# A change to a kernel

A Trainium2 kernel in raw Bass. Each change is traced through the code before it is run; then its result is given, and at the end why.

## The inputs

From the reference program:

~~~python
D_MODEL = 1024
BATCH = 1
SEQ = 256
DEPTH = 2
N_MIXERS = 3
D_PLE = 256
NORM_EPS = 1e-6
Q_BLOCK = 128
NEG_INF = -1e30
MLA_HEADS = 16
MLA_Q_RANK = 384
MLA_KV_RANK = 256
MLA_NOPE = 64
MLA_ROPE = 32
MLA_V = 64
ROPE_THETA = 10000.0
DIL_PATTERNS = ((128, 1), (512, 4), (2048, 16))
DIL_GROUPS = len(DIL_PATTERNS)
DIL_HEADS = 16
DIL_HEAD_DIM = 64
REL_BUCKETS = 32
REL_MAX_DIST = 2048
FOX_HEADS = 16
FOX_HEAD_DIM = 64
D_FF = -(-8 * D_MODEL // (3 * 256)) * 256
HEAD_DIM = 64
N_MIX_HEADS = D_MODEL // HEAD_DIM
CONV_WIDTH = D_MODEL // 4
CONV_GROUPS = CONV_WIDTH // HEAD_DIM
RET_HEADS = (N_MIX_HEADS - CONV_GROUPS) // 2
MOBA_HEADS = N_MIX_HEADS - CONV_GROUPS - RET_HEADS
RET_WIDTH = RET_HEADS * HEAD_DIM
MOBA_WIDTH = MOBA_HEADS * HEAD_DIM
IN_COLS = 4 * RET_WIDTH + 3 * MOBA_WIDTH + 3 * CONV_WIDTH
CONV_K = 3
RET_CHUNK = 128
MOBA_BLOCK = 256
MOBA_TOPK = 3
MOBA_Q_CHUNK = 16
REL_MAX_DIST_2 = 128
ROPE_BASE = 10000.0
DN_ALPHA = (2.0 * DEPTH) ** 0.25
def setup_inputs(seed=0):
    out = dict(first_inputs(seed))
    for name, value in second_inputs(seed + 1).items():
        if name != "x":
            out[name + "_2"] = value
    return out
def setup_inputs(seed=0):
    import zlib
    import numpy as np
    out = dict(_drawn_inputs(seed))
    spreads = {}
    factors = {'rel_bias_2': 4.709}
    for name, (base, spread) in spreads.items():
        noise = np.random.default_rng([zlib.crc32(name.encode()), seed]).standard_normal(out[name].shape)
        drawn = base * np.exp(spread * noise) if base else spread * noise
        out[name] = jnp.asarray(drawn.astype(out[name].dtype))
    for name, factor in factors.items():
        out[name] = (out[name] * factor).astype(out[name].dtype)
    return out
~~~

## The kernel

This version passes the check below. Parts that the changes do not touch are left out, as marked.

~~~python
from contextlib import ExitStack, contextmanager
import math
import numpy as np
import concourse.bass as bass
from concourse import mybir
F32 = mybir.dt.float32
F32R = mybir.dt.float32r
I32 = mybir.dt.int32
BF16 = mybir.dt.bfloat16
ALU = mybir.AluOpType
ACT = mybir.ActivationFunctionType
AX = mybir.AxisListType
P = 128
SEQ = 256
TB = SEQ // P
D = 1024
KT = D // P
D_FF = 2816
FT = D_FF // P
BANK = 512
W = 2048
SLOTS = 6
GROUP = 6
LEAD = 4
HOLD = 3
LANES = 3
MLA_Q, MLA_KV, NOPE, ROPE, MLA_V = 384, 256, 64, 32, 64
MLA_A = MLA_Q + MLA_KV + ROPE
MLA_HD = NOPE + ROPE
MLA_GROUP = 4
MLA_STEPS = 16 // MLA_GROUP
DIL = ((128, 1), (512, 4), (2048, 16))
NG = len(DIL)
PAIRS = 8
HD = 64
RH = 6
RW = RH * HD
BUCKETS = 32
CAUSAL_W = P + 2 * P
SPAN = 3 * P
NEG = -1e30
RMS_EPS, LN_EPS = 1e-6, 1e-5
# ... lines 43 to 45 left out
PROJ_N, FFN_OUT_N = KT // 2, FT // 2
# ... lines 47 to 60 left out
CHUNKS = sum(n * len(ws) for _, n, ws in STAGES)
C_MLA_A = 0
PIECES = tuple((0, kt * BANK, BANK, kt) for kt in range(4)) + tuple((1, kt * BANK, BANK, kt) for kt in range(4)) + (
    (2, 0, 4 * (MLA_A - BANK), 0), (2, 4 * (MLA_A - BANK), 4 * (MLA_A - BANK), 4))
# ... lines 65 to 70 stand in the diff
C_L2 = C_TAIL1 + TAIL1
C_L3 = C_L2 + len(MIX2_WIDTHS) + TAIL2
FIRST = (C_TAIL0, C_TAIL1, C_L2 + len(MIX2_WIDTHS), C_L3 + len(MIX2_WIDTHS))
C_WO = FIRST
C_IN = tuple(c + PROJ_N for c in FIRST)
C_OUT = tuple(c + FT for c in C_IN)
# ... lines 77 to 83 stand in the diff
TURN_HALVES = tuple((n + 3) // 4 for n in TURN_TILES)
TURN_BANKS = tuple(TB * n for n in TURN_HALVES)
BANKS_BEFORE = tuple(sum(TURN_BANKS[:t]) for t in range(len(TURN_TILES)))
TURN_AT = {T_MLA_C: (0, 1, 2, 7), T_PLE0: (2, 3, 4, 5), T_FFN0: (7, 0, 1, 2), T_DIL: (0, 1, 2, 3), T_FFN1: (5, 6, 7, 2),
# ... lines 88 to 91 left out
PAIRS_AT = ((4, 5), (6, 7), (2, 3))
# ... lines 93 to 99 left out
PAIRED = tuple(FT - BEGUN[t] for t in T_FFN)
# ... lines 101 to 103 left out
GAINED = (T_MLA, T_MLA_C, T_FFN0, T_DIL, T_FFN1)
# ... lines 105 to 108 left out
def turn_parts(t, tb):
    for k in range(TURN_HALVES[t]):
        b = tb * TURN_HALVES[t] + k
        yield b, turn_at(t)[b], range(4 * k, min(4 * k + 4, TURN_TILES[t]))
# ... lines 113 to 116 left out
def rows_before(t):
# ... lines 118 to 124 stand in the diff
    bias_tiles = nc.dram_tensor("bias_tiles", [heads_all, P, 2 * P], F32, kind="Internal").ap()
    ctx = ExitStack()
    with ctx:
        def sb(name, shape, dt=F32, at=ctx):
            return at.enter_context(nc.sbuf_tensor(name, shape, dt))
        def sem(name):
            return ctx.enter_context(nc.semaphore(name))
        with ExitStack() as part:
            raw = sb("raw", [P, SLOTS, W], F32, part)
        w_lo = sb("w_lo", [P, SLOTS, W], F32R)
        w_hi = sb("w_hi", [P, SLOTS, W], F32R)
        h = sb("h", [P, TB, D])
        t1 = sb("t1", [P, TB, D])
        xt_both = sb("xt_both", [P, 2, KT, SEQ], F32R)
        xt_hi, xt_lo = xt_both[:, 0], xt_both[:, 1]
        ot_hi = sb("ot_hi", [P, KT, SEQ], F32R)
        ot_lo = sb("ot_lo", [P, KT, SEQ], F32R)
        p_raw = sb("p_raw", [P, 2, 2, SEQ])
        gbuf = sb("gbuf", [P, 2, D])
        ident = sb("ident", [P, P])
        mask = sb("mask", [P, CAUSAL_W])
        gains = sb("gains", [P, len(GAINED), KT])
        fconv = sb("fconv", [P, 2, FT, 3])
        mconv = sb("mconv", [P, 2, 2, 3])
        rcos = sb("rcos", [P, TB, HD // 2])
        rsin = sb("rsin", [P, TB, HD // 2])
        pos_i = sb("pos_i", [P, TB], I32)
        pos_f = sb("pos_f", [P, TB])
        inv_f = sb("inv_f", [P, ROPE // 2])
        cos_p = sb("cos_p", [P, TB, ROPE // 2])
        sin_p = sb("sin_p", [P, TB, ROPE // 2])
        stat = sb("stat", [P, 3 * TB])
        bn6 = sb("bn6", [P, TB, 2, 6])
        mv = sb("mv", [P, TB, 2])
        var = sb("var", [P, 2 * RH])
        rstd = sb("rstd", [P, 2 * RH])
        newton = sb("newton", [P, 2 * RH])
        nhalf = sb("nhalf", [P, 2 * RH])
# ... lines 163 to 175 left out
        with ExitStack() as part:
# ... lines 177 to 179 left out
            a_rows = sb("a_rows", [P, TB, MLA_A], F32, part)
            k_rot = sb("k_rot", [P, TB, ROPE], F32, part)
# ... lines 182 to 199 left out
        with ExitStack() as part:
# ... lines 201 to 204 left out
            mqk = sb("mqk", [P, RH // 2, 2, SEQ], F32, part)
# ... lines 206 to 211 stand in the diff
        cv = lanes[:, :, :, :].rearrange("p a l t -> p (a l t)")[:, 0:4 * SEQ].rearrange("p (b f t) -> p b f t", b=2, f=2)
        def by_head(a, k):
            return a.rearrange("p (h k) -> p h k", k=k)
        psum = ctx.enter_context(nc.psum_tensor("psum", [P, 8, BANK], F32))
        flat = psum[:, :, :].rearrange("p b n -> p (b n)")
        logits = psum[:, 2:2 + RH, 0:CAUSAL_W]
        near, far = slice(0, P), slice(P, CAUSAL_W)
        ret_stats = psum[:, 2, RW:RW + 6 * RH].rearrange("p (k n) -> p k n", n=2 * RH)
# ... lines 220 to 225 stand in the diff
        landed = [sem(f"landed{s}") for s in range(SLOTS)]
        piece_in = [sem(f"piece{k}_in") for k in range(len(PIECES))]
        piece_hi = sem("piece_hi")
        piece_lo = sem("piece_lo")
# ... lines 230 to 232 left out
        chunk_used = sem("chunk_used")
# ... lines 234 to 239 stand in the diff
        bias_src_in = sem("bias_src_in")
# ... lines 241 to 254 left out
        r_ready = sem("r_ready")
        r_turned = sem("r_turned")
        ra_ready = sem("ra_ready")
# ... lines 258 to 261 left out
        h_squared = sem("h_squared")
# ... lines 263 to 270 left out
        a_copied = sem("a_copied")
        ang_ready = sem("ang_ready")
        sincos = sem("sincos")
# ... lines 274 to 331 left out
        dve_step = sem("dve_step")
# ... lines 333 to 335 left out
        def _(sp):
            def load_x(tb):
                sp.dma_start(h[:, tb, :], x[tb * P:(tb + 1) * P, :]).then_inc(x_in[tb], 16)
            def stream(name, i, u, c):
                width = STAGE_WIDTHS[name][u]
                off = sum(STAGE_WIDTHS[name][:u])
                if c >= SLOTS:
                    sp.wait_ge(chunk_used, c - SLOTS + 1)
                src = weights[name][i, :, off:off + width]
                sp.dma_start(raw[:, c % SLOTS, 0:width], src).then_inc(landed[c % SLOTS], 16)
# ... lines 346 to 368 stand in the diff
                    for u in range(len(widths)):
                        if c == C_ROWS:
                            sp.wait_ge(brow_out, NG + 1)
                            for g in range(NG + 1):
# ... lines 373 to 379 stand in the diff
                    cols = slice(half * BANK, (half + 1) * BANK)
                    sp.wait_ge(rows_ready, rows_of(len(TURN_TILES), tb, half))
                    sp.dma_start(out[tb * P:(tb + 1) * P, cols], h[:, tb, cols]).then_inc(stored, 16)
            sp.wait_ge(stored, 16 * 2 * TB)
        @block.gpsimd
        def _(pool):
            for k, (c, at, n, _) in enumerate(PIECES):
                cols = slice(at, at + n)
                pool.wait_ge(piece_hi, k + 1)
                nc.gpsimd.tensor_tensor(w_lo[:, c, cols], raw[:, c, cols], w_hi[:, c, cols].bitcast(F32),
                                        ALU.subtract).then_inc(piece_lo, 1)
            for c in range(C_MLA, CHUNKS):
                s, width = c % SLOTS, WIDTHS[c]
                pool.wait_ge(hi_split, c + 1 - C_MLA)
                nc.gpsimd.tensor_tensor(w_lo[:, s, 0:width], raw[:, s, 0:width], w_hi[:, s, 0:width].bitcast(F32),
                                        ALU.subtract).then_inc(lo_split, 1)
        @block.tensor
        def _(pe):
            def mm(dst, lhsT, rhs, start, stop):
                return nc.tensor.matmul(dst, lhsT, rhs, start=start, stop=stop)
            def split_x(dst, x_hi, x_lo, hi, lo, start, stop):
                mm(dst, x_hi, hi, start, False)
                mm(dst, x_hi, lo, False, False)
                return mm(dst, x_lo, hi, False, stop)
# ... lines 404 to 407 left out
            def chunk(c, cols):
                if c >= C_MLA:
                    pe.wait_ge(lo_split, c + 1 - C_MLA)
                s = c % SLOTS
                n = W // cols
                return (w_hi[:, s, 0:n * cols].rearrange("p (k n) -> p k n", n=cols),
                        w_lo[:, s, 0:n * cols].rearrange("p (k n) -> p k n", n=cols))
            def arrive(t, tb, kt):
                if t is not None and kt % 4 == 0:
                    pe.wait_ge(xt_ready, BANKS_BEFORE[t] + tb * TURN_HALVES[t] + kt // 4 + 1)
            def rows_product(c, cols, kts, lhs, banks, first, last, t=None):
                hi, lo = chunk(c, cols)
# ... lines 420 to 436 left out
            def begin_tiles(t, c, then):
                held = BEGUN[t]
                def part(k, hi, lo, tb):
                    tok = slice(tb * P, (tb + 1) * P)
                    firsts, bank = ROWS_AT[t][0], ROWS_AT[t][tb][k]
                    if tb == 1 and bank in firsts:
                        pe.wait_ge(rows_copied, TB * BEGUN_BEFORE[t] + firsts.index(bank) + 1)
                    for kt in range(KT):
                        arrive(t, tb, kt)
                        ins = split_x(psum[:, bank, 0:2 * P], xt_hi[:, kt, tok], xt_lo[:, kt, tok],
                                      hi[:, kt, :], lo[:, kt, :], kt == 0, kt == KT - 1)
                    ins.then_inc(chunk_used if tb == 1 else rows_made, 1)
                views = []
                for k in range(held):
                    if k == held - 1:
                        turn_block(t, 1)
                    views.append(chunk(c + k, 2 * P))
                    part(k, *views[k], 0)
                def turn_back(k):
                    pe.wait_ge(rows_copied, TB * BEGUN_BEFORE[t] + held + k + 1)
                    for half in range(2):
                        for tb in range(TB):
                            at = half * SEQ + tb * P
                            ins = nc.tensor.transpose(psum[:, TURNED_AT[t][k], at:at + P],
                                                      first_rows[:, k, tb, half * P:(half + 1) * P], ident[:, :])
                    ins.then_inc(rows_turned, 1)
                for k in range(held):
                    part(k, *views[k], 1)
                    if k > 0:
                        turn_back(k - 1)
                then()
                turn_back(held - 1)
# ... lines 469 to 530 left out
            def wide_end(c, n, lhs, at, then, late, down=False, ready=lambda k: None):
# ... lines 532 to 541 left out
                for k, view in enumerate(views):
# ... lines 543 to 549 left out
                    ins.then_inc(chunk_used, 1)
            def turn_block(t, tb, src=h):
                turn_tiles(t, tb, src, True)
            def turn_tiles(t, tb, src, wait=False):
                for k, (b, bank, kts) in enumerate(turn_parts(t, tb)):
                    if wait:
                        pe.wait_ge(rows_ready, rows_of(t, tb, k))
                    for n, kt in enumerate(kts):
                        ins = nc.tensor.transpose(psum[:, bank, n * P:(n + 1) * P], src[:, tb, kt * P:(kt + 1) * P], ident[:, :])
                    ins.then_inc(turned, 1)
            def turn_r(count, t):
                pe.wait_ge(r_ready, count)
                for tb in range(TB):
                    ins = mm(psum[:, R_AT[t], tb * P:(tb + 1) * P], rstd[:, tb:tb + 1].to_broadcast([P, P]), ident[:, :], True, True)
                ins.then_inc(r_turned, 1)
            xt = (xt_hi, xt_lo)
            def ffn(l):
                t = T_FFN[l]
                held = BEGUN[t]
                def hidden_tile(u):
                    k = u - held
                    if k > 0:
                        pe.wait_ge(hidden_ready, l * FT + (1, held)[k - 1] if k < LANES else l * FT + u - LANES + 1)
# ... lines 573 to 579 stand in the diff
                    hidden_tile(u)
                for m in range(FFN_OUT_N - HOLD):
# ... lines 582 to 589 left out
            def wo_part(l, m):
                hi, lo = chunk(C_WO[l] + m, D)
                return lambda tb, midway=None: wide_block(tb, m, hi, lo, PROJ_N, ot, y_at("wo", l), False, midway)
            def ple(l, t, then):
# ... lines 594 to 599 left out
                gate3 = chunk(C_GATE[l] + 3, D)
                wide_block(0, 3, *gate3, PROJ_N, xt, gate_at).then_inc(gate0_ready, 1)
                pe.wait_ge(p_ready, l + 1)
                proj = chunk(C_PROJ[l], D)
                wide_block(0, 0, *proj, 1, ot, proj_at).then_inc(y0_ready, 1)
# ... lines 605 to 632 stand in the diff
            pe.wait_ge(a_copied, 1)
            turn_tiles(T_MLA_C, 0, a_rows)
# ... lines 635 to 637 left out
            pe.wait_ge(a_copied, TB)
# ... lines 639 to 811 left out
            def d_step(pair):
# ... lines 813 to 818 left out
                d_turn(pair, 1)
# ... lines 820 to 826 stand in the diff
            for pair in range(PAIRS - 1):
                d_step(pair)
            last = PAIRS - 1
            d_scores(last, 1)
            pe.wait_ge(d_ready, 2)
            pe.wait_ge(d_maxed, 4 * last + 1)
            wide_chunk(C_WO[1], 0, PROJ_N, ot, y_at("wo", 1), second=lambda: pe.wait_ge(d_maxed, 4 * last + 2))
# ... lines 834 to 844 left out
            wo1(1).then_inc(chunk_used, 1)
            wo2(1).then_inc(chunk_used, 1)
            turn_block(T_FFN1, 0)
            wo3(1).then_inc(chunk_used, 1)
            ffn(1)
            ple(1, T_PLE1, T_MIX2)
            for l in (2, 3):
# ... lines 852 to 856 left out
                def mix_part(k, hi, lo, tb):
                    b, half = divmod(k, 2)
                    arrive(t, tb, 4 * half)
                    tok = slice(tb * P, (tb + 1) * P)
# ... lines 861 to 945 left out
        def _(act):
# ... lines 947 to 956 left out
            def turn_hi_block(t, dst, tb):
                tok = slice(tb * P, (tb + 1) * P)
                for b, at, kts in turn_parts(t, tb):
                    act.wait_ge(turned, BANKS_BEFORE[t] + b + 1)
                    for n, kt in enumerate(kts):
                        src = psum[:, at, n * P:(n + 1) * P]
                        if t in GAINED:
                            ins = nc.scalar.activation(dst[:, kt, tok], src, ACT.Copy, scale=table_of(gains, GAINED, t, kt))
                    if t not in GAINED:
                        ins = nc.scalar.activation(dst[:, kts.start:kts.stop, tok],
                                                   psum[:, at, 0:len(kts) * P].rearrange("p (k t) -> p k t", t=P), ACT.Copy)
                    ins.then_inc(turned_hi, 1)
# ... lines 969 to 971 left out
            def h_squares(tb):
                squares(tb, h[:, tb, :], 2 * TB + tb).then_inc(h_squared, 1)
# ... lines 974 to 997 left out
            def copy_rows(t, tb, ks):
                for k in ks:
                    if tb == 0:
                        act.wait_ge(rows_made, BEGUN_BEFORE[t] + k + 1)
                    else:
                        act.wait_ge(chunk_used, FIRST_OF[t] + k + 1)
                    nc.scalar.activation(first_rows[:, k, tb, :], psum[:, ROWS_AT[t][tb][k], 0:2 * P],
                                         ACT.Copy).then_inc(rows_copied, 1)
            def load_gain(row, slot):
                act.dma_start(gbuf[:, slot, :], gain_rows[row:row + 1, :].to_broadcast([P, D])).then_inc(g_in[slot], 16)
            def ffn(l):
# ... lines 1009 to 1011 left out
                for u in range(FT):
                    if u >= held:
                        k = (u - held) % LANES
                        first = PAIRS_AT[k][0]
                        act.wait_ge(chunk_used, C_IN[l] + u + 1)
                        nc.scalar.activation(rest[:, k], psum[:, first:first + 2, SEQ:2 * SEQ], ACT.Copy).then_inc(rest_ready, 1)
# ... lines 1018 to 1020 left out
                    if u + 2 < BEGUN[T_FFN[l]]:
# ... lines 1022 to 1027 stand in the diff
                for m in range(1, FFN_OUT_N - 1):
                    ahead(C_OUT[l] + m, LEAD)
                last = C_OUT[l] + FFN_OUT_N - 1
                if l < 2:
                    border((T_PLE0, T_PLE1)[l], ("out", l), last, False)
# ... lines 1033 to 1038 left out
            def ple(l, then):
                for m in range(PROJ_N - 1):
                    ahead(C_GATE[l] + m, LEAD)
                for tb in range(TB):
                    if tb == 0:
                        act.wait_ge(gate0_ready, l + 1)
                    else:
                        ahead(C_GATE[l] + PROJ_N - 1, LEAD)
                        act.wait_ge(chunk_used, C_PROJ[l])
                    nc.scalar.activation(t1[:, tb, :], flat[:, 2 * tb * BANK:(2 * tb + 2) * BANK],
                                         ACT.Sigmoid).then_inc(sig_ready, 1)
                border(then, None, C_PROJ[l], then == T_DIL)
            pieces = [0]
            def hi_piece(count=1):
                for k in range(pieces[0], pieces[0] + count):
                    c, at, n, _ = PIECES[k]
# ... lines 1055 to 1069 stand in the diff
            ahead(C_MLA, 2)
            def a_squares(tb):
                act.wait_ge(a_copied, tb + 1)
                nc.scalar.activation(unused[tb][:, 0:MLA_Q], a_rows[:, tb, 0:MLA_Q], ACT.Square, scale=MLA_Q ** -0.5,
                                     accum_out=stat[:, tb:tb + 1])
                nc.scalar.activation(unused[tb][:, MLA_Q:MLA_Q + MLA_KV], a_rows[:, tb, MLA_Q:MLA_Q + MLA_KV],
                                     ACT.Square, scale=MLA_KV ** -0.5,
                                     accum_out=stat[:, TB + tb:TB + tb + 1]).then_inc(squared, 1)
# ... lines 1078 to 1091 stand in the diff
                turn_hi_block(T_MLA_C, xt_hi, tb)
            a_squares(1)
            def bias_copy(g):
                n, (bank, at) = 16 if g < NG else RH, BIAS_AT[g]
                act.wait_ge(bias_made, g + 1)
                nc.scalar.activation(brow[at:at + n, g, :], psum[at:at + n, bank, 0:SPAN], ACT.Copy).then_inc(brow_out, 1)
# ... lines 1098 to 1100 left out
            def mla_heads(at):
                c = C_MLA + 3 * at
                if at == 0:
                    ahead(c)
                    act.wait_ge(ra_ready, 1)
# ... lines 1106 to 1111 left out
                act.wait_ge(chunk_used, c + 1)
# ... lines 1113 to 1119 left out
                for tb in range(TB):
                    ins = nc.scalar.activation(k_rows[:, tb, :, 0:NOPE],
                                               psum[:, 5, tb * gk:(tb + 1) * gk].rearrange("p (h d) -> p h d", d=NOPE), ACT.Copy,
                                               scale=rstd[:, 6 + tb:7 + tb])
# ... lines 1124 to 1246 left out
            for u in range(6):
# ... lines 1248 to 1254 stand in the diff
            last = PAIRS - 1
            d_exp(last, 0)
            ahead(C_WO[1])
            d_exp(last, 1)
            d_pcopy(last, 0)
            d_out(last - 1)
# ... lines 1261 to 1270 left out
            for l in (2, 3):
# ... lines 1272 to 1278 left out
                for b in range(3):
# ... lines 1280 to 1283 left out
                    for tb in range(TB):
                        src = psum[:, b % 2 + 2 * tb, :]
# ... lines 1286 to 1335 left out
        def _(dve):
            v = nc.vector
            steps = [0, None, 0]
            def step(ins):
                steps[0] += 1
                ins.then_inc(dve_step, 1)
                dve.wait_ge(dve_step, steps[0] if steps[1] is None else steps[0] + steps[1] * steps[2])
# ... lines 1343 to 1371 left out
            def rsqrt_of(src, eps):
                rounds = [of_col(k) for k in src]
                for k in src:
                    ins = v.tensor_scalar(var[:, k:k + 1], src[k], eps, None, ALU.add)
                step(ins)
# ... lines 1377 to 1383 stand in the diff
            def rms_r():
                rms_rs[0] += 1
                dve.wait_ge(h_squared, TB * rms_rs[0])
                rsqrt_of({k: stat[:, 2 * TB + k:2 * TB + k + 1] for k in range(TB)}, RMS_EPS).then_inc(r_ready, 1)
# ... lines 1388 to 1390 left out
            def y_ready(y, tb):
                if tb == 0:
                    dve.wait_ge(y0_ready, YS.index(y) + 1)
                else:
                    dve.wait_ge(chunk_used, y_chunk(*y) + 1)
            def add_rms_y(y, slot, load, t):
                dve.wait_ge(g_in[slot], 16 * load)
                for tb in range(TB):
                    y_ready(y, tb)
                    rows = y_rows(y, tb)
                    def gain(half):
                        cols = slice(half * BANK, (half + 1) * BANK)
# ... lines 1403 to 1412 left out
                    for half in range(2):
                        cols = slice(half * BANK, (half + 1) * BANK)
# ... lines 1415 to 1417 left out
            def turn_lo_block(t, hi, lo, tb, hi_here=False):
                tok = slice(tb * P, (tb + 1) * P)
                for b, at, kts in turn_parts(t, tb):
                    if hi_here:
                        dve.wait_ge(turned, BANKS_BEFORE[t] + b + 1)
                        for n, kt in enumerate(kts):
                            ins = v.tensor_scalar(hi[:, kt, tok], psum[:, at, n * P:(n + 1) * P],
                                                  table_of(gains, GAINED, t, kt), None, ALU.mult)
                        ins.then_inc(turned_hi, 1)
                    dve.wait_ge(turned_hi, BANKS_BEFORE[t] + b + 1)
                    tiles = lambda a: a[:, kts.start:kts.stop, tok]
                    wide = lambda a: a[:, 0:len(kts) * P].rearrange("p (k t) -> p k t", t=P)
                    if t in GAINED:
                        for n, kt in enumerate(kts):
                            ins = v.scalar_tensor_tensor(lo[:, kt, tok], psum[:, at, n * P:(n + 1) * P],
                                                         table_of(gains, GAINED, t, kt),
                                                         hi[:, kt, tok].bitcast(F32), ALU.mult, ALU.subtract)
                    else:
                        ins = v.tensor_tensor(tiles(lo), wide(psum[:, at, :]), tiles(hi).bitcast(F32), ALU.subtract)
                    ins.then_inc(xt_ready, 1)
# ... lines 1438 to 1440 left out
            def ffn(l):
                t = T_FFN[l]
                held = BEGUN[t]
                def tile(u, i):
# ... lines 1445 to 1458 left out
                    else:
# ... lines 1460 to 1464 left out
                        v.scalar_tensor_tensor(s[:, 2:], g[:, 0:SEQ - 2], cw[0], s[:, 2:], ALU.mult,
                                               ALU.add).then_inc(conv_ready, 1)
                    dve.wait_ge(gate_ready, l * FT + j + 1)
                    hi = ht_hi[:, j, :] if i is None else ht_hi[:, bass.ds(j, 1), :].rearrange("p a t -> p (a t)")
                    lo = ht_lo[:, j, :] if i is None else ht_lo[:, bass.ds(j, 1), :].rearrange("p a t -> p (a t)")
                    step(v.tensor_tensor(up, up, gate[:, u % LANES, :], ALU.mult))
                    step(v.tensor_copy(hi, up))
                    v.tensor_tensor(lo, up, hi.bitcast(F32), ALU.subtract).then_inc(hidden_ready, 1)
                full = PAIRED[l] // LANES
                for u in range(held):
                    tile(u, None)
                with loop(full, LANES * (4 if l < 2 else 5)) as i:
                    for u in range(held, held + LANES):
                        tile(u, i)
# ... lines 1479 to 1484 stand in the diff
                for tb in range(TB):
                    dve.wait_ge(sig_ready, TB * l + tb + 1)
                    y_ready(("proj", l), tb)
                    rows = flat[:, (4 + 2 * tb) * BANK:(6 + 2 * tb) * BANK]
                    for half in range(2):
                        cols = slice(half * BANK, (half + 1) * BANK)
                        step(v.tensor_tensor(rows[:, cols], rows[:, cols], t1[:, tb, cols], ALU.mult))
                        v.tensor_tensor(h[:, tb, cols], rows[:, cols], h[:, tb, cols], ALU.add).then_inc(rows_ready, 1)
                    turn_lo_block(then, xt_hi, xt_lo, tb)
            def layer_norm(y, load, t=None):
                for tb in range(TB):
                    rows = y_rows(y, tb)
                    for half in range(2):
# ... lines 1498 to 1501 left out
                        cols = slice(half * BANK, (half + 1) * BANK)
# ... lines 1503 to 1514 left out
                    for half in range(2):
                        cols = slice(half * BANK, (half + 1) * BANK)
                        v.scalar_tensor_tensor(h[:, tb, cols], rows[:, cols], rstd[:, tb:tb + 1], gbuf[:, 1, cols],
                                               ALU.mult, ALU.add).then_inc(rows_ready, 1)
                    if t is not None:
                        turn_lo_block(t, xt_hi, xt_lo, tb)
            def rotate(x1, x2, cos, sin, tmp):
                v.tensor_tensor(tmp[0], x1, cos, ALU.mult)
                v.tensor_tensor(tmp[1], x2, sin, ALU.mult)
                v.tensor_tensor(tmp[2], x2, cos, ALU.mult)
# ... lines 1525 to 1536 stand in the diff
            c3 = float(np.float32(two_pi - c1 - c2))
            rounder = 1.5 * 2 ** 23
            turns, kept, size = [psum[:, 4, k * TB * ROPE // 2:(k + 1) * TB * ROPE // 2].rearrange("p (b f) -> p b f", b=TB)
                                 for k in range(3)]
            step(v.tensor_copy(pos_f[:, :], pos_i[:, :]))
# ... lines 1542 to 1550 left out
            step(v.tensor_tensor(size, kept, ang[:, 2], ALU.max))
            v.tensor_scalar(ang[:, 1], size, -1.0, math.pi / 2, ALU.mult, ALU.add).then_inc(ang_ready, 1)
# ... lines 1553 to 1560 stand in the diff
                step(v.tensor_tensor(w, w, half, ALU.mult))
                ins = v.scalar_tensor_tensor(y, w, 1.5, y, ALU.add, ALU.mult)
                if n < 2:
                    step(ins)
# ... lines 1565 to 1571 stand in the diff
            near4, far4 = slice(0, MLA_GROUP * P), slice(MLA_GROUP * P, MLA_GROUP * CAUSAL_W)
            def mla_rope(at):
# ... lines 1574 to 1578 left out
            def mla_kT(at, bank=5):
                dve.wait_ge(k_turned, at + 1)
                v.tensor_copy(kT[:, :, :].rearrange("p h t -> p (h t)"),
                              flat[0:MLA_HD, bank * BANK:(bank + 2) * BANK]).then_inc(k_ready, 1)
# ... lines 1583 to 1588 stand in the diff
                                                msk.unsqueeze(1).to_broadcast([P, MLA_GROUP, k]), ALU.mult, ALU.add))
                    v.tensor_reduce(of(nmax, qb), by_head(prob0[:, part], k), AX.X, ALU.max, negate=True).then_inc(maxed, 1)
# ... lines 1591 to 1593 left out
            def mla_out(at):
# ... lines 1595 to 1600 left out
                v.tensor_tensor(ot_lo[:, bass.ds(2 * at, 2), :].rearrange("p j t -> p (j t)"), psum[:, 7, :],
                                ot_hi[:, bass.ds(2 * at, 2), :].rearrange("p j t -> p (j t)").bitcast(F32),
                                ALU.subtract).then_inc(ot_ready, 1)
# ... lines 1604 to 1683 left out
            rms_r()
            r_rows(rb_ffn, 3, T_FFN1)
# ... lines 1686 to 1691 stand in the diff
                for part in range(2):
# ... lines 1693 to 1757 left out
                dve.wait_ge(chunk_used, c + 15)
                step(v.tensor_tensor(taken, taken, acc, ALU.mult))
                step(v.tensor_copy(ot_hi[:, 6:8, :], taken))
                v.tensor_tensor(ot_lo[:, 6:8, :], taken, ot_hi[:, 6:8, :].bitcast(F32), ALU.subtract).then_inc(cv_ready, 1)
                for tb in range(TB):
                    v.tensor_tensor(t1[:, tb, 0:RW], o_rows[:, tb], ret[:, tb, 3 * RW:], ALU.mult).then_inc(ret_gated, 1)
                dve.wait_ge(m_hi, n + 1)
                v.tensor_tensor(ot_lo[:, 3:6, :].rearrange("p j t -> p (j t)"), flat[:, 4 * BANK:4 * BANK + 3 * SEQ],
                                ot_hi[:, 3:6, :].rearrange("p j t -> p (j t)").bitcast(F32), ALU.subtract).then_inc(m_ready, 1)
                turn_lo((T_RET2, T_RET3)[n], ot_hi, ot_lo)
                layer_norm(("wo", l), 3 + 2 * n, T_FFN[l])
                ffn(l)
# ... lines 1770 to 1776 stand in the diff
    for g in range(NG + 1):
# ... lines 1778 to 1791 left out
def constants():
    q, k = np.arange(P)[:, None], np.arange(P)[None, :]
    tri = np.where(k <= q, 0.0, NEG).astype(np.float32)
    causal = np.concatenate([tri, np.zeros((P, P), np.float32), tri], axis=1)
# ... lines 1796 to 1798 left out
    decay = (np.concatenate([far[:, :, 0:P], far], axis=2) * HD ** -0.5).astype(np.float32)
# ... lines 1800 to 1811 left out
def pad(chunk, width=W):
    full = np.zeros((P, width), chunk.dtype)
# ... lines 1814 to 1817 left out
def paired(w, n, left, right, step=P):
# ... lines 1819 to 1831 left out
    out["w_mla_heads"] = [[tile(uq, range(0, 3), slice(i * nq, (i + 1) * nq)),
                           tile(uk, range(0, 2), slice(i * nk, (i + 1) * nk)),
                           tile(uv, range(0, 2), slice(i * nk, (i + 1) * nk))] for i in range(MLA_STEPS)]
# ... lines 1835 to 1841 left out
        at = lambda g, kind: (3 * g + kind) * D + i * P
# ... lines 1843 to 1856 left out
def kernel(**inputs):
# ... lines 1858 to 1860 left out
    feat = lambda g: g.reshape(-1, P).T
    ones = np.ones((P, KT), np.float32)
    norm_g = a["norm_g"]
    c_gain = np.concatenate([feat(a["mla_q_norm"][0]), feat(a["mla_kv_norm"][0]), ones[:, 0:3]], axis=1)
    by_turn = {T_MLA: feat(norm_g[0, 0]), T_MLA_C: c_gain, T_FFN0: feat(norm_g[0, 2]),
# ... lines 1866 to 1871 stand in the diff
    arrays["gain_rows"] = np.stack([norm_g[0, 1], norm_g[0, 3], norm_g[1, 1], norm_g[1, 3]] + [
        a[n][l] for l in range(2) for n in ("ln1_g_2", "ln1_b_2", "ln2_g_2", "ln2_b_2")])
    arrays["rel_table"] = a["rel_bias"]
    arrays["rel_table_2"] = a["rel_bias_2"]
    arrays["ffn_conv"] = np.ascontiguousarray(a["ffn_conv_w_2"].reshape(2, 3, FT, P).transpose(3, 0, 2, 1))
# ... lines 1877 to 1885 left out
    build(nc, weights=streams, out=out, **aps)
    got = run_bass_kernel_spmd(nc, [{**arrays, **weights}], core_ids=[0])
    return got.results[0]["out"].reshape(1, SEQ, D)
~~~

## The check

Each version is built for the chip and then run in the instruction-level simulator with its race detector on. The run must end, and the outputs must be finite and agree with the reference within bounds. A version can fail by a data race, a semaphore race, a deadlock, NaN or inf, wrong values, a read of memory that it has not written, or a refusal by the build. The simulator fills memory that was never written with NaN and refuses most reads of bytes that still belong to an earlier tile.

## Change 1, to the kernel above

~~~diff
--- before.py
+++ after.py
@@ -65,6 +65,7 @@
 C_MLA = 3
 C_ROWS = C_MLA + 3 + SLOTS
 K_FIRST_AT = 1
+WARM = 12
 C_TAIL0 = C_MLA + MLA_STEPS * 3
 C_DIL = C_TAIL0 + TAIL1
 C_TAIL1 = C_DIL + PAIRS * 6
@@ -77,7 +78,7 @@
 C_GATE = tuple(c + FFN_OUT_N for c in C_OUT[:2])
 C_PROJ = tuple(c + PROJ_N for c in C_GATE)
 C_MIX = (C_MLA_A, C_DIL, C_L2, C_L3)
-TURN_TILES = (8, 5, 8, 8, 8, 8, 8, 8, 3, 8, 8, 3, 8)
+TURN_TILES = (0, 5, 8, 8, 8, 8, 8, 8, 3, 8, 8, 3, 8)
 (T_MLA, T_MLA_C, T_FFN0, T_PLE0, T_DIL, T_FFN1, T_PLE1,
  T_MIX2, T_RET2, T_FFN2, T_MIX3, T_RET3, T_FFN3) = range(len(TURN_TILES))
 T_FFN = (T_FFN0, T_FFN1, T_FFN2, T_FFN3)
@@ -118,7 +119,7 @@
     return 2 * TB * sum(u not in (T_RET2, T_RET3) for u in range(T_FFN0, t))
 def rows_of(t, tb, half):
     return rows_before(t) + 2 * tb + half + 1
-def build(nc, x, pT, positions, inv_freq, gain_fm, gain_rows, onehot, rel_table, rel_table_2, causal, decay,
+def build(nc, x, xT, pT, positions, inv_freq, gain_fm, gain_rows, onehot, rel_table, rel_table_2, causal, decay,
           ret_cos, ret_sin, ffn_conv, mix_conv, identity, weights, out):
     heads_all = NG * 16 + RH
     bias_rows = nc.dram_tensor("bias_rows", [heads_all, SPAN], F32, kind="Internal").ap()
@@ -206,6 +207,7 @@
             mvr = sb("mvr", [P, TB, RH, HD], F32, part)
             mbias = sb("mbias", [P, RH, CAUSAL_W], F32, part)
         probT2 = mbias[:, :, :].rearrange("p h k -> p (h k)").rearrange("p (j q) -> p j q", q=P)
+        x_cols = t1[:, :, :].rearrange("p b f -> p (b f)").rearrange("p (k t) -> p k t", t=SEQ)
         first_rows = t1[:, :, :].rearrange("p b f -> p (b f)").rearrange("p (k b f) -> p k b f", b=TB, f=2 * P)
         gate, conv = lanes[:, 0], lanes[:, 1]
         d_rest = lanes[:, :, :, :].rearrange("p a l t -> p (a l t)").rearrange("p (u h t) -> p u h t", h=2, t=SEQ)
@@ -220,6 +222,7 @@
         def y_rows(y, tb):
             return flat[:, y_at(*y)[tb] * BANK:y_at(*y)[tb] * BANK + D]
         staging = (gate, conv)
+        warm = ot_hi[:, 0:2, :].rearrange("p k t -> p (k t)")
         unused = [s.rearrange("p a t -> p (a t)").bitcast(BF16)[:, 0:D] for s in staging]
         def table_of(tab, turns, t, kt):
             return tab[:, turns.index(t), kt:kt + 1]
@@ -234,6 +237,12 @@
         const_in = sem("const_in")
         p_in = sem("p_in")
         x_in = [sem(f"x{tb}_in") for tb in range(TB)]
+        xT_in = [sem(f"xT{k}_in") for k in range(KT // 2)]
+        x_hi_ready = sem("x_hi_ready")
+        x_lo_ready = sem("x_lo_ready")
+        warm_set = sem("warm_set")
+        ang_in = sem("ang_in")
+        mask_in = sem("mask_in")
         ident_in = sem("ident_in")
         gains_in = sem("gains_in")
         g_in = [sem("g0_in"), sem("g1_in")]
@@ -346,23 +355,26 @@
             def load_piece(k):
                 c, at, n, _ = PIECES[k]
                 sp.dma_start(raw[:, c, at:at + n], weights["w_mla_a"][0, :, c * W + at:c * W + at + n]).then_inc(piece_in[k], 16)
-            load_x(0)
+            sp.dma_start(gains[:, :, :], gain_fm).then_inc(gains_in, 16)
+            for k in range(KT // 2):
+                sp.dma_start(x_cols[:, 2 * k:2 * k + 2, :], xT[:, 2 * k:2 * k + 2, :]).then_inc(xT_in[k], 16)
+                load_piece(2 * k)
+                load_piece(2 * k + 1)
+            for k in range(KT, len(PIECES)):
+                load_piece(k)
             sp.dma_start(ident[:, :], identity).then_inc(ident_in, 16)
-            sp.dma_start(gains[:, :, :], gain_fm).then_inc(gains_in, 16)
-            load_piece(0)
-            load_piece(1)
-            load_x(1)
-            for k in range(2, len(PIECES)):
-                load_piece(k)
-            for dst, src in ((inv_f[:, :], inv_freq), (pos_i[:, :], positions), (mask[:, :], causal),
-                             (fconv[:, :, :, :], ffn_conv), (mconv[:, :, :, :], mix_conv),
-                             (rcos[:, :, :], ret_cos), (rsin[:, :, :], ret_sin)):
-                sp.dma_start(dst, src).then_inc(const_in, 16)
-            sp.dma_start(p_raw[:, :, :, :], pT).then_inc(p_in, 16)
+            for tb in range(TB):
+                load_x(tb)
+            sp.dma_start(inv_f[:, :], inv_freq).then_inc(ang_in, 16)
+            sp.dma_start(pos_i[:, :], positions).then_inc(ang_in, 16)
+            stream("w_mla_heads", 0, 0, C_MLA)
             sp.dma_start(oneh[:, :, :], onehot).then_inc(bias_src_in, 16)
             sp.wait_ge(table_set, 1)
             sp.dma_start(table[0:BUCKETS, 0:NG * 16], rel_table).then_inc(bias_src_in, 16)
             sp.dma_start(table[0:BUCKETS, NG * 16:], rel_table_2).then_inc(bias_src_in, 16)
+            stream("w_mla_heads", 0, 1, C_MLA + 1)
+            stream("w_mla_heads", 0, 2, C_MLA + 2)
+            sp.dma_start(mask[:, :], causal).then_inc(mask_in, 16)
             c = C_MLA
             for name, n, widths in STAGES[1:]:
                 for i in range(n):
@@ -373,7 +385,13 @@
                                 rows = 16 if g < NG else RH
                                 at = BIAS_AT[g][1]
                                 sp.dma_start(bias_rows[16 * g:16 * g + rows, :], brow[at:at + rows, g, :]).then_inc(rows_stored, 16)
-                        stream(name, i, u, c)
+                        if c >= C_MLA + 3:
+                            stream(name, i, u, c)
+                        if c == C_ROWS - 1:
+                            for dst, src in ((fconv[:, :, :, :], ffn_conv), (mconv[:, :, :, :], mix_conv),
+                                             (rcos[:, :, :], ret_cos), (rsin[:, :, :], ret_sin)):
+                                sp.dma_start(dst, src).then_inc(const_in, 16)
+                            sp.dma_start(p_raw[:, :, :, :], pT).then_inc(p_in, 16)
                         c += 1
             for tb in range(TB):
                 for half in range(2):
@@ -573,7 +591,7 @@
                     paired_product(C_IN[l] + u, PAIRS_AT[k % LANES])
                 def then():
                     if l < 2:
-                        turn_r((2, 4)[l], t)
+                        turn_r((1, 3)[l], t)
                     hidden_tile(held)
                 begin_tiles(t, C_IN[l], then)
                 for u in range(held + 1, FT):
@@ -605,28 +623,41 @@
                 wide_block(1, 3, *gate3, PROJ_N, xt, gate_at).then_inc(chunk_used, 1)
                 turn_block(then, 0)
                 wide_block(1, 0, *proj, 1, ot, proj_at).then_inc(chunk_used, 1)
-            def piece(k):
-                return lambda kt: pe.wait_ge(piece_lo, 1 + max(p for p, (c, _, _, first) in enumerate(PIECES) if c == k and first <= kt))
-            def a_product(c, cols, kts, at, first, last):
-                hi, lo = chunk(c, cols)
-                arrived = piece(c)
+            def a_first(kt):
+                pe.wait_ge(x_lo_ready, kt + 1)
+                pe.wait_ge(piece_hi, kt + 1)
+                c, at, n, _ = PIECES[kt]
+                cols, start, stop = slice(at, at + n), kt == 0, kt == KT - 1
+                hi, lo = w_hi[:, c, cols], w_lo[:, c, cols]
                 for tb in range(TB):
                     tok = slice(tb * P, (tb + 1) * P)
-                    for j, kt in enumerate(kts):
-                        arrived(j)
-                        arrive(T_MLA, tb, kt)
-                        ins = split_x(psum[:, at[tb], 0:cols], xt_hi[:, kt, tok], xt_lo[:, kt, tok], hi[:, j, :], lo[:, j, :],
-                                      first and j == 0, last and j == len(kts) - 1)
-                    if tb == 0 and c == 2:
+                    mm(psum[:, 2 * tb, :], xt_hi[:, kt, tok], hi, start, False)
+                    mm(psum[:, 2 * tb, :], xt_lo[:, kt, tok], hi, False, False)
+                pe.wait_ge(piece_lo, kt + 1)
+                for tb in range(TB):
+                    ins = mm(psum[:, 2 * tb, :], xt_hi[:, kt, tb * P:(tb + 1) * P], lo, False, stop)
+                if kt % 4 == 3:
+                    ins.then_inc(chunk_used, 1)
+            def a_rest():
+                n = MLA_A - BANK
+                hi, lo = chunk(2, n)
+                for tb in range(TB):
+                    tok = slice(tb * P, (tb + 1) * P)
+                    for kt in range(KT):
+                        if tb == 0 and kt % 4 == 0:
+                            pe.wait_ge(piece_lo, KT + kt // 4 + 1)
+                        ins = split_x(psum[:, 2 * tb + 1, 0:n], xt_hi[:, kt, tok], xt_lo[:, kt, tok], hi[:, kt, :], lo[:, kt, :],
+                                      kt == 0, kt == KT - 1)
+                    if tb == 0:
                         ins.then_inc(a0_ready, 1)
                 ins.then_inc(chunk_used, 1)
+            pe.wait_ge(warm_set, 1)
+            for _ in range(WARM):
+                mm(psum[:, 3, :], warm[:, 0:P], warm, True, True)
+            for kt in range(KT):
+                a_first(kt)
+            a_rest()
             pe.wait_ge(ident_in, 16)
-            for tb in range(TB):
-                pe.wait_ge(x_in[tb], 16)
-                turn_tiles(T_MLA, tb, h)
-            for half in range(2):
-                a_product(half, BANK, range(4 * half, 4 * half + 4), (0, 2), half == 0, half == 1)
-            a_product(2, MLA_A - BANK, range(KT), (1, 3), True, True)
             def bias(g):
                 n, (bank, at) = 16 if g < NG else RH, BIAS_AT[g]
                 mm(psum[at:at + n, bank, 0:SPAN], table[:, 16 * g:16 * g + n], oneh[:, g, :], True, True).then_inc(bias_made, 1)
@@ -820,7 +851,7 @@
                 for n in range(3):
                     d_values(n, nxt)
                 d_values_sum(pair, par)
-            begin_tiles(T_DIL, C_DIL, lambda: turn_r(3, T_DIL))
+            begin_tiles(T_DIL, C_DIL, lambda: turn_r(2, T_DIL))
             d_tiles(2, 0)
             for n in range(3):
                 d_values(n, 0)
@@ -1022,6 +1053,7 @@
                         copy_rows(T_FFN[l], 1, [u + 2])
                     ahead(C_IN[l] + u + 1, LEAD)
                 if l < 2:
+                    act.wait_ge(p_in, 16)
                     nc.scalar.activation(ot_hi[:, 0:2, :], p_raw[:, l], ACT.Copy).then_inc(p_hi_ready, 1)
                 else:
                     load_norm(2 * (l - 2) + 1)
@@ -1055,15 +1087,17 @@
                     act.wait_ge(piece_in[k], 16)
                     nc.scalar.activation(w_hi[:, c, at:at + n], raw[:, c, at:at + n], ACT.Copy).then_inc(piece_hi, 1)
                 pieces[0] += count
-            act.wait_ge(x_in[0], 16)
-            h_squares(0)
-            hi_piece()
             act.wait_ge(gains_in, 16)
-            turn_hi_block(T_MLA, xt_hi, 0)
-            hi_piece()
-            act.wait_ge(x_in[1], 16)
-            h_squares(1)
-            hi_piece(8)
+            for kt in range(KT):
+                if kt % 2 == 0:
+                    act.wait_ge(xT_in[kt // 2], 16)
+                nc.scalar.activation(xt_hi[:, kt, :], x_cols[:, kt, :], ACT.Copy,
+                                     scale=table_of(gains, GAINED, T_MLA, kt)).then_inc(x_hi_ready, 1)
+                hi_piece()
+            hi_piece(2)
+            for tb in range(TB):
+                act.wait_ge(x_in[tb], 16)
+                h_squares(tb)
             ahead(C_MLA)
             load_gain(0, 0)
             load_gain(1, 1)
@@ -1078,14 +1112,13 @@
             act.wait_ge(ang_ready, 1)
             nc.scalar.activation(sin_p[:, :, :], ang[:, 0], ACT.Sin)
             nc.scalar.activation(cos_p[:, :, :], ang[:, 1], ACT.Sin).then_inc(sincos, 1)
-            act.wait_ge(r_ready, 1)
             for tb in range(TB):
                 if tb == 0:
                     act.wait_ge(a0_ready, 1)
                 else:
                     act.wait_ge(chunk_used, 3)
-                nc.scalar.activation(a_rows[:, tb, :], flat[:, 2 * tb * BANK:2 * tb * BANK + MLA_A], ACT.Copy,
-                                     scale=rstd[:, tb:tb + 1]).then_inc(a_copied, 1)
+                nc.scalar.activation(a_rows[:, tb, :], flat[:, 2 * tb * BANK:2 * tb * BANK + MLA_A],
+                                     ACT.Copy).then_inc(a_copied, 1)
                 if tb == 0:
                     a_squares(0)
             for tb in range(TB):
@@ -1248,7 +1281,7 @@
                 d_chunk(u, 0)
                 if u == 2:
                     d_rest_copy(2, 0)
-            act.wait_ge(r_ready, 3)
+            act.wait_ge(r_ready, 2)
             d_copy(0)
             for pair in range(PAIRS - 1):
                 d_step(pair)
@@ -1377,7 +1410,7 @@
                 step(rsqrt_begin(rounds))
                 return rsqrt_end(rounds)
             squares = [0]
-            rms_rs = [0]
+            rms_rs = [1]
             def sums_ready():
                 squares[0] += 1
                 dve.wait_ge(squared, squares[0])
@@ -1479,6 +1512,7 @@
                 for u in range(held + full * LANES, FT):
                     tile(u, None)
                 if l < 2:
+                    dve.wait_ge(p_in, 16)
                     dve.wait_ge(p_hi_ready, l + 1)
                     v.tensor_tensor(ot_lo[:, 0:2, :], p_raw[:, l], ot_hi[:, 0:2, :].bitcast(F32), ALU.subtract).then_inc(p_ready, 1)
             def ple(l, then):
@@ -1525,12 +1559,17 @@
                 step(v.tensor_tensor(tmp[3], x1, sin, ALU.mult))
                 v.tensor_tensor(x1, tmp[0], tmp[1], ALU.subtract)
                 return v.tensor_tensor(x2, tmp[2], tmp[3], ALU.add)
+            v.memset(warm.bitcast(F32), 0.0).then_inc(warm_set, 1)
             v.memset(table[:, :], 1.0).then_inc(table_set, 1)
             dve.wait_ge(gains_in, 16)
-            turn_lo_block(T_MLA, xt_hi, xt_lo, 0)
-            turn_lo_block(T_MLA, xt_hi, xt_lo, 1, True)
-            rms_r()
-            dve.wait_ge(const_in, 16 * CONSTS)
+            for kt in range(KT):
+                if kt % 2 == 0:
+                    dve.wait_ge(xT_in[kt // 2], 16)
+                full = psum[:, 4 + kt % 4, kt // 4 * SEQ:kt // 4 * SEQ + SEQ]
+                step(v.tensor_scalar(full, x_cols[:, kt, :], table_of(gains, GAINED, T_MLA, kt), None, ALU.mult))
+                dve.wait_ge(x_hi_ready, kt + 1)
+                v.tensor_tensor(xt_lo[:, kt, :], full, xt_hi[:, kt, :].bitcast(F32), ALU.subtract).then_inc(x_lo_ready, 1)
+            dve.wait_ge(ang_in, 32)
             two_pi = 2 * math.pi
             c1 = 6.28125
             c2 = float(np.float32(np.round((two_pi - c1) * 2 ** 20) / 2 ** 20))
@@ -1553,8 +1592,13 @@
             turn_lo(T_MLA_C, xt_hi, xt_lo)
             sums_ready()
             sums_ready()
-            a, y, half, w = [k[:, 4:4 + 2 * TB] for k in (var, rstd, nhalf, newton)]
-            step(v.tensor_scalar(a, stat[:, 0:2 * TB], RMS_EPS, None, ALU.add))
+            dve.wait_ge(h_squared, TB)
+            a, y, half, w = [k[:, 4:4 + 3 * TB] for k in (var, rstd, nhalf, newton)]
+            step(v.tensor_scalar(a[:, 2 * TB:], stat[:, 2 * TB:3 * TB], RMS_EPS, None, ALU.add))
+            for k in range(2):
+                ins = v.scalar_tensor_tensor(a[:, k * TB:(k + 1) * TB], a[:, 2 * TB:], RMS_EPS, stat[:, k * TB:(k + 1) * TB],
+                                             ALU.mult, ALU.add)
+            step(ins)
             step(rsqrt_begin([(a, y, half, w)]))
             for n in range(3):
                 step(v.tensor_tensor(w, y, y, ALU.mult))
@@ -1565,7 +1609,9 @@
             ins.then_inc(ra_ready, 1)
             dve.wait_ge(sincos, 1)
             half = ROPE // 2
-            step(v.tensor_copy(k_rot[:, :, :], a_rows[:, :, MLA_Q + MLA_KV:]))
+            for tb in range(TB):
+                ins = v.tensor_scalar(k_rot[:, tb, :], a_rows[:, tb, MLA_Q + MLA_KV:], rstd[:, 8 + tb:9 + tb], None, ALU.mult)
+            step(ins)
             step(rotate(k_rot[:, :, 0:half], k_rot[:, :, half:], cos_p[:, :, :], sin_p[:, :, :],
                         [rtmp[:, k, :, 0, :] for k in range(4)]))
             v.tensor_copy(k_rows[:, :, :, NOPE:], k_rot[:, :, :].unsqueeze(2).to_broadcast([P, TB, MLA_GROUP, ROPE])).then_inc(k_roped, 1)
@@ -1583,6 +1629,7 @@
             def mla_softmax(at):
                 parts = ((near4, psum[:, 0, :], mask[:, 0:P], P), (far4, flat[:, BANK:3 * BANK], mask[:, P:], SEQ))
                 of = lambda tile, qb: tile[:, qb * MLA_GROUP:(qb + 1) * MLA_GROUP]
+                dve.wait_ge(mask_in, 16)
                 for qb, (part, src, msk, k) in enumerate(parts):
                     dve.wait_ge(scored, 2 * at + qb + 1)
                     step(v.scalar_tensor_tensor(by_head(prob0[:, part], k), by_head(src, k), MLA_HD ** -0.5,
@@ -1686,6 +1733,7 @@
             ffn(1)
             add_rms_y(("out", 1), 1, 2, T_PLE1)
             ple(1, T_MIX2)
+            dve.wait_ge(const_in, 16 * CONSTS)
             for l in (2, 3):
                 n = l - 2
                 c = C_MIX[l]
@@ -1770,7 +1818,7 @@
                 layer_norm(("out", l), 4 + 2 * n, T_MIX3 if l == 2 else None)
 STAGE_WIDTHS = {name: ws for name, _, ws in STAGES}
 WIDTHS = [w for _, n, ws in STAGES for _ in range(n) for w in ws]
-CONSTS = 7
+CONSTS = 4
 def bucket_rows():
     d = (2 * P - 1 - np.arange(SPAN)).astype(np.int64)
     rows = np.zeros((BUCKETS + 1, NG + 1, SPAN), np.float32)
@@ -1866,6 +1914,7 @@
                T_DIL: feat(norm_g[1, 0]), T_FFN1: feat(norm_g[1, 2])}
     arrays = constants()
     arrays["x"] = a["x"][0]
+    arrays["xT"] = np.ascontiguousarray(a["x"][0].T.reshape(KT, P, SEQ).transpose(1, 0, 2))
     arrays["pT"] = np.ascontiguousarray(a["p"][:, 0].transpose(0, 2, 1).reshape(2, 2, P, SEQ).transpose(2, 0, 1, 3))
     arrays["positions"] = np.ascontiguousarray(a["positions"][0].reshape(TB, P).T)
     arrays["gain_fm"] = np.stack([by_turn[t] for t in GAINED], axis=1)
~~~

### Trace

1. The hunks, in order.
- Constants: `WARM = 12`; `TURN_TILES[0]` goes from 8 to 0.
- `build` gains `xT`. `x_cols` is a view of `t1`; `warm` is a view of `ot_hi[:, 0:2]`.
- New semaphores: `xT_in[4]`, `x_hi_ready`, `x_lo_ready`, `warm_set`, `ang_in`, `mask_in`.
- SP: reordered loads. Chunks 3 to 5 are streamed by hand, and the constants are issued at `C_ROWS - 1`.
- PE: `turn_r` counts drop by one; `a_first` and `a_rest` replace `a_product` on banks 0 to 3; warm matmuls go to bank 3.
- ACT: `p_in` wait, `xt_hi` made from `x_cols`, `h_squares` later, `a_rows` copied without `rstd`, `r_ready` 3 becomes 2.
- DVE: `rms_rs = [1]`, `p_in` wait, `xt_lo` through banks 4 to 7, `ang_in`, rsqrt over six columns, `k_rot` scaled by `rstd[:, 8 + tb]`, waits on `mask_in` and `const_in`.
- Host: `CONSTS = 4`, array `xT`.

2. Do the turn counts stay consistent? `TURN_HALVES[0] = (0+3)//4 = 0`, so `BANKS_BEFORE[T_MLA_C]` falls from 4 to 0. The removed T_MLA turns made 4 increments of `turned`, `turned_hi` and `xt_ready`. Every printed wait uses `BANKS_BEFORE`, and both sides lose 4. `rows_before` starts at T_FFN0 and does not move.

3. `chunk_used`: `a_first` increments at kt=3 and kt=7, then `a_rest` once, giving 3. ACT's `chunk_used` wait of 3 for tb=1 matches, and so does SP's release of slots 0 to 2 for chunks 6 to 8. Chunk 0's last reader is kt=3 and chunk 1's is kt=7, in agreement with `PIECES`.

4. Piece order: SP loads pieces 0 to 7, then 8 and 9. ACT makes `piece_hi` 1 to 8 inside the kt loop, then two more. Pool follows. PE at kt=0 waits for `x_lo_ready` 1, `piece_hi` 1 and `piece_lo` 1; at kt=7, for 8 of each. `a_rest` waits for `piece_lo` 9, then 10. No cycle: ACT needs only DMA, DVE needs ACT's `x_hi_ready`, and PE needs all of them.

5. Is `x_cols` complete before its reads? Transfer k fills kt=2k and 2k+1; ACT and DVE each wait `xT_in[kt//2]` at even kt. The host array is `[P, KT, SEQ]`, with feature kt*128+p at `[p, kt]`, matching `feat`. `t1` is [P, 2, 1024], or 2048 columns, exactly 8×256.

6. Does DVE's `full` collide with PE? kt=0 uses bank 4 columns 0:256, kt=3 bank 7, kt=4 bank 4 columns 256:512, kt=7 bank 7. PE is on banks 0, 2 and 3 then, and on 1 and 3 in `a_rest`. Later PE work follows its wait `x_lo_ready` 8, which follows DVE's last read of `full`. The `step` after each write of `full` orders DVE's own read.

7. Warm matmuls: `warm` is 512 columns set to zero by the memset, and `warm_set` is waited for. They write bank 3 with start set; `a_rest` later starts bank 3 afresh on the same engine. Later `ot_hi` writes come after much PE work. The memset writes through a float32 view of float32r storage; no printed line shows whether the builder objects, so nothing is claimed.

8. `r_ready`: the first `rms_r` is gone, so the remaining increments are 1 (FFN0), 2 (DIL), 3 (FFN1). PE waits 1, 2, 3 and ACT waits 2. `rms_rs = [1]` makes the next wait `h_squared` 4, after the two initial squares.

9. SP: chunks 3 to 5 need no slot wait. In the loop they are skipped by `c >= C_MLA + 3`, while `c` still advances. At c=11 the four constants and `p_raw` are issued. `const_in` reaches 64 = 16*4; the DVE wait precedes the mixers. `ang_in` reaches 32 with two loads. `mask_in` precedes the softmax. `p_raw` readers on ACT and DVE wait `p_in`.

10. Is the algebra right with unscaled `a_rows`? With A = mean(h²)+eps and y the raw product, the inner norm is y/sqrt(mean(y²) + eps·A). The code sets `a[:, 2*TB:]` to A under `step`, then `a[k] = A*RMS_EPS + stat`. Columns 4:10 fit in width 12. Column 8+tb is 1/sqrt(A), needed by the rope part. `6 + tb` still names the kv norm. The values are right if each read sees finished data.

11. Who orders the reads of `rstd`? The last Newton round is `ins = v.scalar_tensor_tensor(y, w, 1.5, y, ...)`, with `if n < 2: step(ins)`. At n=2 there is no `step`; the instruction carries only `ins.then_inc(ra_ready, 1)`. `y` is `rstd[:, 4:10]`, so columns 8 and 9 are written here.

12. The next DVE lines are `dve.wait_ge(sincos, 1)` and `v.tensor_scalar(k_rot[:, tb, :], ..., rstd[:, 8 + tb:9 + tb], ...)`. Does `sincos` imply `ra_ready`? ACT increments `sincos` after the Sin pair, which waits only for `ang_ready`, and before it copies `a_rows`. `squared` is produced after those copies and DVE has already waited for it. So `sincos` is already 1 when the last round issues and orders nothing after it. No wait on `ra_ready` stands on DVE; its printed waiter is ACT.

13. Does the engine's own order cover it? The Trainium skill's VectorE page says the DRAIN does not make a same-engine read-after-write safe: with no semaphore between, a `[P,1]` value used as the next op's per-partition scalar was read stale in every trial, and a semaphore removed it. This is the same pattern: tb=0 directly follows the write. The former line, `v.tensor_copy` of `a_rows`, read no `rstd`, so the missing wait was harmless before. The kernel puts `step` between its other printed dependent DVE pairs.

14. Other new DVE pairs: `a[:, 2*TB:]` is stepped before the k loop; both loop writes go to disjoint columns and the later one is stepped; both `k_rot` writes are followed by `step(ins)` before `rotate`. These close.

15. Weighing: counts, slots, banks and algebra hold on the printed lines. The unordered read of `rstd` columns 8 and 9 after their final write is present on every schedule and comes before any output. The race detector should report it first; the stale value would otherwise be a Newton round short. The forecast is a data race.

Verdict before the run: it fails with a data race (chance of passing: 7 in 100).

### Result

The version failed with a data race.

~~~text
RaceCondition: Single-core race (core 0)
READ(rstd) without proper synchronization with prior op WRITE(rstd) which is DVE instruction #56, but this READ is only synchronized with DVE instructions through #55.
Prior Instruction I-11777 : DVE TensorScalarPtr wait:S[dve_step]>=31 out=[dt.float32@rstd_set+4:[[12, 128], [1, 6]]] in=[dt.float32@newton_set+4:[[12, 128], [1, 6]], 1.5, dt.float32@rstd_set+4:[[12, 128], [1, 6]]] op0=AluOpType.add reverse0=False op1=AluOpType.mult reverse1=False apply_transpose=False is_tensor_scalar_addr=False is_scalar_tensor_tensor=True is_tensor_tensor_scan=False negate_second_output=False  update:S[ra_ready]++1
Current Instruction I-11779 : DVE TensorScalarPtr wait:S[sincos]>=1 out=[dt.float32@k_rot_set:[[64, 128], [1, 32]]] in=[dt.float32@a_rows_set+640:[[1344, 128], [1, 32]], dt.float32@rstd_set+8:[[12, 128], [1, 1]]] op0=AluOpType.mult reverse0=False op1=AluOpType.bypass reverse1=False apply_transpose=False is_tensor_scalar_addr=False is_scalar_tensor_tensor=False is_tensor_tensor_scan=False negate_second_output=False 
~~~

## Trying a fix

Steps 11 to 13 found this. DVE #56, I-11777, is the last Newton write of `rstd[:, 4:10]`, marked only by `ra_ready`; I-11779 reads column 8 after waiting for `sincos` alone, so it is ordered only through #55. DVE must wait for `ra_ready` first, which covers both `tb` reads.

~~~diff
--- before.py
+++ after.py
@@ -1608,4 +1608,5 @@
                     step(ins)
             ins.then_inc(ra_ready, 1)
+            dve.wait_ge(ra_ready, 1)
             dve.wait_ge(sincos, 1)
             half = ROPE // 2
~~~

The final Newton write increments `ra_ready` on completion, so the new wait orders both reads, columns 8 and 9, after it. No count changes: ACT still waits for 1, and DVE has issued the increment before it waits, so no cycle arises. The remaining risk is a second fault that the first one hid, in reused PSUM or `t1` bytes or in left-out readers of the delayed constants. The printed lines show none, so passing is likely. Chance of passing: 82 in 100.

The patched version passed the check.

The pass confirms in the simulator that the read of `rstd` is now ordered; the patched version was not run on a chip. The patch cures the fault: DVE waits for the completion of the write itself. Nothing stands between the two waits and the first read of `rstd`, so no other work is held back, and no part of the change is given up. The printed lines show no second place to mend.

## Why change 1 failed

The Trainium skill's VectorE page gives the rule: the DRAIN does not make a same-engine read-after-write safe. A semaphore or one intervening DVE op removed the stale read of a `[P,1]` scalar operand. A chip would likely be harmed: the tb = 0 rope rows may be scaled by a value one round short. Before the change the same unstepped write stood, but `v.tensor_copy` of `a_rows` read no `rstd`.

The trace in hindsight. The forecast was right, by the real cause. Steps 11 and 12 decided it by finding that the third round carries only `ra_ready` and that `sincos` precedes it; step 13 supplied the rule.

Step 13 is false in one place: "The kernel puts `step` between its other printed dependent DVE pairs". With `hi_here`, `turn_lo_block` orders its write and read of `hi` by `turned_hi`, without `step`.

Step 7's statement that later `ot_hi` writes come after much PE work rested on left-out lines. The pass of the patched version settles for the build and the simulator the doubt about the memset through a float32 view, and it agrees with the recounted semaphores and reordered loads.

To carry over. When a change makes an instruction read bytes that an earlier instruction on the same VectorE queue wrote, find the semaphore wait or the explicit drain that orders the read after their last write, especially where the final loop round skips its wait.
